# A change to a kernel

A Trainium2 kernel in Tile. Each change is traced through the code before it is run; then its result is given, and at the end why.

## The inputs

From the reference program:

~~~python
D_MODEL = 1024
BATCH = 1
SEQ = 1024
DEPTH = 1
N_META = 16
EPS = 1e-6
ATT_HEADS = 8
ATT_KV_HEADS = 2
ATT_GROUP = ATT_HEADS // ATT_KV_HEADS
HEAD_DIM = 64
WINDOW = 128
ATT_BLOCK = 128
ROPE_THETA = 10000.0
GLA_HEADS = 4
GLA_DK = 256
GLA_DV = 512
GLA_DK_HEAD = GLA_DK // GLA_HEADS
GLA_DV_HEAD = GLA_DV // GLA_HEADS
GLA_RANK = 16
GLA_TAU = 16.0
GLA_CHUNK = 16
D_FF = 2816
CONV_WIDTH = 3
ATT_Q = ATT_HEADS * HEAD_DIM
ATT_KV = ATT_KV_HEADS * HEAD_DIM
SPLIT_SIZES = (ATT_Q, ATT_KV, ATT_KV, GLA_DK, GLA_DK, GLA_DV, GLA_DV, GLA_RANK, D_MODEL, D_MODEL)
SPLIT_POINTS = tuple(int(s) for s in np.cumsum(SPLIT_SIZES)[:-1])
D_IN = int(sum(SPLIT_SIZES))
kernel_name = "hybrid_swa_sink_gla_convglu_block"
_first_inputs = setup_inputs
_narrow_inputs = setup_inputs
~~~

The reference program's inputs, by name, type and shape:

~~~text
x: float32 [1, 1024, 1024]
meta_tokens: float32 [16, 1024]
mix_norm: float32 [1, 1024]
w_in: float32 [1, 1024, 4368]
b_in: float32 [1, 4368]
w_alpha: float32 [1, 16, 256]
b_alpha: float32 [1, 256]
attn_sinks: float32 [1, 8]
gla_head_norm: float32 [1, 128]
w_proj_attn: float32 [1, 512, 1024]
w_proj_gla: float32 [1, 512, 1024]
w_out: float32 [1, 1024, 1024]
ffn_norm: float32 [1, 1024]
w_up: float32 [1, 1024, 5632]
conv_w: float32 [1, 3, 2816]
conv_b: float32 [1, 2816]
w_down: float32 [1, 2816, 1024]
final_norm: float32 [1024]
~~~

## The kernel

This version passes the check below.

~~~python
from contextlib import ExitStack
import concourse.bass as bass
import concourse.tile as tile
from concourse import mybir
from concourse.masks import make_identity
from concourse._compat import with_exitstack
F32 = mybir.dt.float32
F32R = mybir.dt.float32r
U8 = mybir.dt.uint8
I32 = mybir.dt.int32
AF = mybir.ActivationFunctionType
ALU = mybir.AluOpType
AX = mybir.AxisListType
PSUM = bass.MemoryType.PSUM
P = 128
D = 1024
KT = D // P
T = 1040
NM = 16
QS = 14
NQ = T - QS
NFF = 22
FF = 2816
EPS = 1e-6
NEG = -1.0e30
DECAY_MAX = 64.0
LAG = 2
PRB = (1, 1, 1, 1)
LEAD = 0
NPOS = 4
MA, MB = 2, 1
SPAN = 37
ATT = (1, 0, 2, 3, 4, 5, 6, 7, 8)
CF = 512
POOL_X = ()
CL = 8
AQ, AK, AV, GQ, GK, GV, GR, GL, GA, GB = 0, 512, 640, 768, 1024, 1280, 1792, 2304, 2320, 3344
TILES = [(0, NM)] + [(NM + P * i, P) for i in range(8)]
CH_ALL = [(0, 272), (272, 384), (656, 384)]
CH_Q = [(14, 258), (272, 384), (656, 384)]
CH_E = [(14, 342), (356, 342), (698, 342)]
CH_V = [(16, 340), (356, 342), (698, 342)]
LEVELS = (64, 32, 16, 8, 4, 2)
@with_exitstack
def hybrid_block(ctx, tc, x, meta, mix_norm, w_in, b_in, w_alpha, b_alpha, sinks, ghn,
                 w_pa, w_pg, w_out, ffn_norm, w_up, conv_w, conv_b, w_down, fnorm,
                 rope_c, rope_s, masks, out):
    nc = tc.nc
    pe, act, dve, pool, sp = nc.tensor, nc.scalar, nc.vector, nc.gpsimd, nc.sync
    x = x[0]
    w_in, w_up, w_down, w_out = w_in[0], w_up[0], w_down[0], w_out[0]
    w_pa, w_pg, w_alpha = w_pa[0], w_pg[0], w_alpha[0]
    out = out[0]
    def f32(ap):
        return ap.bitcast(F32)
    cp = ctx.enter_context(tc.tile_pool(name="cp", bufs=1))
    big = ctx.enter_context(tc.tile_pool(name="big", bufs=1))
    wp = ctx.enter_context(tc.tile_pool(name="wp", bufs=2))
    dp = ctx.enter_context(tc.tile_pool(name="dp", bufs=1, space=bass.MemoryType.DRAM))
    ps = ctx.enter_context(tc.tile_pool(name="ps", bufs=1, space=PSUM))
    PB = {"mm": 3, "s": 2, "pt": 1, "pv": 2}
    def bank(tag, name):
        return ps.tile([P, 512], F32, tag=tag, bufs=PB[tag], name=name)
    def split(st, hi, lo):
        act.copy(hi, st)
        dve.tensor_tensor(lo, st, f32(hi), ALU.subtract)
    def strip(parts, nk, name):
        st = wp.tile([P, KT, P], F32, tag="wst", name=f"st_{name}")
        hi = wp.tile([P, KT, P], F32R, tag="whi", name=f"hi_{name}")
        lo = wp.tile([P, KT, P], F32R, tag="wlo", name=f"lo_{name}")
        for d, s in parts(st):
            sp.dma_start(d, s)
        split(st[:, :nk], hi[:, :nk], lo[:, :nk])
        return hi, lo
    def cols(w, c0, nk):
        return lambda st: [(st[:, :nk], w[:, c0:c0 + P].rearrange("(k p) n -> p k n", p=P))]
    def dense(wt, rh, rl, nk, n, name):
        hi, lo = wt
        o = bank("mm", f"d_{name}")
        for k in range(nk):
            pe.matmul(o[:, :n], hi[:, k, :], rh(k), start=(k == 0), stop=False)
            pe.matmul(o[:, :n], hi[:, k, :], rl(k), start=False, stop=False)
            pe.matmul(o[:, :n], lo[:, k, :], rh(k), start=False, stop=(k == nk - 1))
        return o
    def rsqrt_act(dst, ms, tmp):
        act.activation(tmp, ms, AF.Sqrt, bias=eps_c[:ms.shape[0]], scale=1.0)
        dve.reciprocal(dst, tmp)
    def rsqrt_newton(y, x, t, ti):
        dve.tensor_scalar(x, x, EPS, None, ALU.add)
        dve.tensor_scalar(ti, x.bitcast(I32), 1, None, ALU.logical_shift_right)
        dve.tensor_scalar(y.bitcast(I32), ti, -1.0, 1597463007.0, ALU.mult, ALU.add)
        for _ in range(3):
            dve.tensor_tensor(t, y, y, ALU.mult)
            dve.scalar_tensor_tensor(t, t, -0.5, x, ALU.mult, ALU.mult)
            dve.scalar_tensor_tensor(y, t, 1.5, y, ALU.add, ALU.mult)
    eps_c = cp.tile([P, 1], F32, name="eps_c")
    pool.memset(eps_c, EPS)
    warm = cp.tile([P, 1], F32, name="warm")
    act.activation(warm, eps_c, AF.Sqrt)
    ident = cp.tile([P, P], F32, name="ident")
    make_identity(nc, ident)
    uh = big.tile([P, KT, T], F32R, tag="A", name="uh")
    ul = big.tile([P, KT, T], F32R, tag="B", name="ul")
    xs = [big.tile([P, 4, D], F32, tag=t, name=f"xs{t}") for t in ("C1", "C2")]
    keep = tc.alloc_tile_pool(name="keep", bufs=1)
    ks_ = [[keep.tile([P, T], F32R, name=f"ks{kv}{z}") for z in range(2)] for kv in range(2)]
    vs_ = [keep.tile([P, 10, P], F32R, name=f"vs{kv}") for kv in range(2)]
    gq = keep.tile([P, 2, T], F32, name="gq")
    gk = keep.tile([P, 2, T], F32, name="gk")
    ebl = keep.tile([P, 9, 2], F32, name="ebl")
    at0 = keep.tile([NM, 4, NM], F32, name="at0")
    y0 = keep.tile([P, 4, 2], F32, name="y0")
    gate_d = dp.tile([20 * P, NQ], F32, name="gate_d")
    gv_d = dp.tile([T, 512], F32, name="gv_d")
    early = tc.alloc_tile_pool(name="early", bufs=1)
    gbc = early.tile([P, D], F32, name="gbc")
    crow = early.tile([P, P], F32, name="crow")
    ccol = cp.tile([P, P], F32, name="ccol")
    bcol = ccol[:, 0:32]
    fcol = ccol[:, 32:40]
    cwb = ccol[:, 40:128].rearrange("p (t f) -> p t f", t=4)
    def const_load():
        rows = [(0, 4, 0, b_in[0, AQ:AQ + 256].rearrange("(j p) -> j p", p=64)),
                (0, 4, 64, b_in[0, AQ + 256:AQ + 512].rearrange("(j p) -> j p", p=64)),
                (4, 5, 0, b_in[0, AK:AK + P].rearrange("(j p) -> j p", p=P)),
                (5, 9, 0, b_in[0, GQ:GQ + 512].rearrange("(j p) -> j p", p=P)),
                (9, 13, 0, b_in[0, GR:GR + 512].rearrange("(j p) -> j p", p=P)),
                (13, 29, 0, b_in[0, GA:GA + 2048].rearrange("(j p) -> j p", p=P)),
                (29, 31, 0, b_alpha[0].rearrange("(j p) -> j p", p=P)),
                (31, 32, 0, ghn[0].rearrange("(j p) -> j p", p=P)),
                (32, 40, 0, ffn_norm[0].rearrange("(j p) -> j p", p=P)),
                (40, 106, 0, conv_w[0].rearrange("t (f p) -> (t f) p", p=P)),
                (106, 128, 0, conv_b[0].rearrange("(f p) -> f p", p=P))]
        for a, b, c, v in rows:
            sp.dma_start(crow[a:b, c:c + v.shape[1]], v)
    def const_turn():
        tp = bank("pt", "ctp")
        pe.transpose(tp[:, :P], crow, ident)
        dve.tensor_copy(ccol, tp[:, :P])
    mkf = cp.tile([P, P], F32, name="mkf")
    mkn = cp.tile([P, P], F32, name="mkn")
    mkt = early.tile([P, P], F32, name="mkt")
    mk = cp.tile([P, P], U8, name="mk")
    mu = cp.tile([P, P], U8, name="mu")
    m0f = early.tile([2, NM], F32, name="m0f")
    m0 = cp.tile([2, NM], U8, name="m0")
    ones_m = cp.tile([P, P], F32, name="ones_m")
    ones_r = cp.tile([P, 1], F32, name="ones_r")
    def mask_make():
        pool.memset(ones_m, 1.0 / D)
        pool.memset(ones_r, 1.0)
        for t, sh, cm, st, base in ((mkf, [P, P], -1, 1, 0), (mkt, [P, P], 1, -1, 0), (m0f, [2, NM], 1, -1, QS)):
            pool.memset(t, 1.0)
            pool.affine_select(out=t, in_=t, compare_op=ALU.is_ge, fill=0.0, base=base,
                               pattern=[[st, sh[1]]], channel_multiplier=cm)
        pool.tensor_scalar(mkn, mkf, -1.0, 1.0, ALU.mult, ALU.add)
        pool.tensor_copy(mk, mkt)
        pool.tensor_copy(mu, mkf)
        pool.tensor_copy(m0, m0f)
    def x_load(i):
        t0, n = TILES[i]
        sp.dma_start(xs[(i % 8) // 4][:n, i % 4], meta if i == 0 else x[t0 - NM:t0 - NM + n])
    junk = early.tile([P, D], F32, name="junk")
    def x_norm(i):
        t0, n = TILES[i]
        xt = xs[(i % 8) // 4][:n, i % 4]
        ss = early.tile([P, 3], F32, tag="ss", bufs=4, name=f"ss{i}")
        act.activation(junk[:n], xt, AF.Square, scale=1.0 / 32.0, accum_out=ss[:n, 0:1])
        rsqrt_act(ss[:n, 2:3], ss[:n, 0:1], ss[:n, 1:2])
        if i in POOL_X:
            pool.tensor_tensor(xt, xt, gbc[:n], ALU.mult)
            dve.tensor_scalar(xt, xt, ss[:n, 2:3], None, ALU.mult)
        else:
            dve.scalar_tensor_tensor(xt, xt, ss[:n, 2:3], gbc[:n], ALU.mult, ALU.mult)
    def x_turn(i):
        t0, n = TILES[i]
        xt = xs[(i % 8) // 4][:n, i % 4]
        for h in range(2):
            tp = bank("s" if h else "pv", f"tp{i}_{h}")
            for k in range(4):
                pe.transpose(tp[:, k * P:k * P + n], xt[:, (h * 4 + k) * P:(h * 4 + k + 1) * P],
                             ident[:n, :n])
            tv = tp.rearrange("p (k n) -> p k n", k=4)[:, :, :n]
            hv = uh[:, h * 4:h * 4 + 4, t0:t0 + n]
            act.copy(hv, tv)
            dve.tensor_tensor(ul[:, h * 4:h * 4 + 4, t0:t0 + n], tv, f32(hv), ALU.subtract)
    def ur(t, c0, n):
        return lambda k: t[:, k, c0:c0 + n]
    def qparts(j):
        def f(st):
            return [(st[:, :, hf * 64:hf * 64 + 64],
                     w_in[:, AQ + (j + 4 * hf) * 64:AQ + (j + 4 * hf) * 64 + 64].rearrange(
                         "(k p) n -> p k n", p=P)) for hf in range(2)]
        return f
    def pparts(i):
        def f(st):
            return [(st[hf * 64:hf * 64 + 64, 0:4],
                     w_pa[hf * 256:hf * 256 + 256, i * P:i * P + P].rearrange("(j p) n -> p j n", p=64))
                    for hf in range(2)] + \
                   [(st[:, 4:8], w_pg[:, i * P:i * P + P].rearrange("(k p) n -> p k n", p=P))]
        return f
    def gplan(a, b):
        return [(f"g{g}", cols(w_in, (GR + g * P) if g < 4 else (GA + (g - 4) * P), KT), KT) for g in range(a, b)]
    plan = [("q4", cols(w_in, AK, KT), KT)] + [(f"q{j}", qparts(j), KT) for j in range(4)]
    plan += [(f"gk{s}", cols(w_in, GK + s * P, KT), KT) for s in range(2)]
    plan += gplan(0, 4)
    plan += [(f"gq{s}", cols(w_in, GQ + s * P, KT), KT) for s in range(2)]
    plan += gplan(4, 20)
    plan += [(f"p{i}", pparts(i), KT) for i in range(KT)]
    for z in range(2):
        plan += [(f"wo{i}_{z}", cols(w_out, i * P, KT), KT) for i in range(KT)]
    for f in range(NFF):
        plan += [(f"ua{f}", cols(w_up, f * P, KT), KT), (f"uv{f}", cols(w_up, FF + f * P, KT), KT)]
    ready = []
    def fetch(m=2):
        while len(ready) < m and plan:
            nm, parts, nk = plan.pop(0)
            ready.append((nm, strip(parts, nk, nm)))
    def take(name):
        fetch(1 if name == "q4" else 2)
        nm, wt = ready.pop(0)
        assert nm == name, (nm, name)
        return wt
    def run(name, chunks, consume, between=lambda c0: None):
        wt = take(name)
        for c0, n in chunks:
            between(c0)
            consume(dense(wt, ur(uh, c0, n), ur(ul, c0, n), KT, n, f"{name}_{c0}"), c0, n)
    mask_make()
    x_load(0)
    x_load(1)
    act.dma_start(gbc, mix_norm[0].partition_broadcast(P))
    x_load(2)
    x_norm(0)
    x_norm(1)
    x_turn(0)
    x_norm(2)
    x_turn(1)
    fetch(1)
    for i in (3, 4, 5, 6, 7, 8):
        x_load(i)
        if i == CL:
            const_load()
    x_norm(3)
    x_turn(2)
    x_norm(4)
    cs = early.tile([P, T], F32, name="cs")
    sn = early.tile([P, T], F32, name="sn")
    c1 = None
    def x_more(c0):
        if c0 == 0:
            const_turn()
            x_norm(5)
            x_turn(3)
        elif c0 == 272:
            x_norm(6)
            x_turn(4)
            x_norm(7)
            x_turn(5)
            fetch(1)
        else:
            x_norm(8)
            for i in (6, 7, 8):
                x_turn(i)
            for b in range(4):
                sp.dma_start(cs[b * 32:b * 32 + 32], rope_c)
                sp.dma_start(sn[b * 32:b * 32 + 32], rope_s[(b % 2) * 32:(b % 2) * 32 + 32])
    for j in (4, 0, 1, 2, 3):
        isk = j == 4
        o0 = 0 if isk else QS
        rt = early.tile([P, T], F32, tag="rt", bufs=2, name=f"rt{j}")
        rs = early.tile([P, T], F32, tag="rs", bufs=1, name=f"rs{j}")
        run(f"q{j}", CH_ALL if isk else CH_Q,
            lambda o, c0, n: act.activation(rt[:, c0:c0 + n], o[:, :n], AF.Identity,
                                            bias=bcol[:, j:j + 1], scale=1.0),
            x_more if isk else lambda c0: None)
        if isk:
            c1 = big.tile([P, 4, NQ], F32, tag="C1", name="c1")
        for b in range(4):
            act.dma_start(rs[b * 32:b * 32 + 32, o0:], rt[(b ^ 1) * 32:(b ^ 1) * 32 + 32, o0:])
        pool.tensor_tensor(rs[:, o0:], rs[:, o0:], sn[:, o0:], ALU.mult)
        dve.tensor_tensor(rt[:, o0:], rt[:, o0:], cs[:, o0:], ALU.mult)
        if isk:
            dve.tensor_tensor(rt, rt, rs, ALU.add)
            for kv in range(2):
                r, ro = slice(kv * 64, kv * 64 + 64), slice(64 - kv * 64, P - kv * 64)
                kh, kl = ks_[kv]
                act.copy(kh[r], rt[r])
                dve.tensor_tensor(kl[r], rt[r], f32(kh[r]), ALU.subtract)
                act.copy(kh[ro], rt[r])
                pool.tensor_copy(kl[ro], f32(kl[r]))
        else:
            dve.tensor_tensor(c1[:, j, :], rt[:, o0:], rs[:, o0:], ALU.add)
    early.release()
    bgq8 = cp.tile([P, 2], F32, name="bgq8")
    dve.tensor_scalar(bgq8, bcol[:, 5:7], 0.125, None, ALU.mult)
    tm = tc.alloc_tile_pool(name="tm", bufs=1)
    btm = tm.tile([P, 656], F32, name="btm")
    act.dma_start(btm[:, 0:P], b_in[0, AV:AV + P].partition_broadcast(P))
    act.dma_start(btm[:, P:640], b_in[0, GV:GV + 512].partition_broadcast(P))
    act.dma_start(btm[:, 640:656], b_in[0, GL:GL + 16].partition_broadcast(P))
    wal = tm.tile([NM, 256], F32, name="wal")
    act.dma_start(wal, w_alpha)
    glT = tm.tile([NM, T], F32, name="glT")
    vp = tm.tile([P, P], F32, name="vp")
    pool.memset(vp, 0.0)
    def evac_gq(dst, bias, scale, s):
        return lambda o, c0, n: act.activation(dst[:, s, c0:c0 + n], o[:, :n], AF.Identity,
                                               bias=bias, scale=scale)
    def split_v(i, n, src):
        for kv in range(2):
            sv = src[:n, kv * 64:kv * 64 + 64]
            hi = vs_[kv][:n, i, kv * 64:kv * 64 + 64]
            lo = vs_[kv][:n, i, 64 - kv * 64:P - kv * 64]
            act.copy(hi, sv)
            pool.tensor_tensor(lo, sv, f32(hi), ALU.subtract)
    def tm_weights(hf):
        th = tm.tile([P, KT, 328], F32R, tag="th", name=f"th{hf}")
        tl = tm.tile([P, KT, 328], F32R, tag="tl", name=f"tl{hf}")
        for k in range(KT):
            st = tm.tile([P, 328], F32, tag="tst", bufs=2, name=f"tst{hf}_{k}")
            r = slice(k * P, k * P + P)
            if hf == 0:
                sp.dma_start(st[:, 0:P], w_in[r, AV:AV + P])
                sp.dma_start(st[:, P:328], w_in[r, GV:GV + 200])
            else:
                sp.dma_start(st[:, 0:312], w_in[r, GV + 200:GV + 512])
                sp.dma_start(st[:, 312:328], w_in[r, GL:GL + 16])
            split(st, th[:, k, :], tl[:, k, :])
        return th, tl
    def tm_run(hf, th, tl):
        for i, (t0, n) in enumerate(TILES):
            o = bank("mm", f"tm{hf}_{i}")
            for k in range(KT):
                a, b = uh[:, k, t0:t0 + n], ul[:, k, t0:t0 + n]
                pe.matmul(o[:n, :328], a, th[:, k, :], start=(k == 0), stop=False)
                pe.matmul(o[:n, :328], a, tl[:, k, :], start=False, stop=False)
                pe.matmul(o[:n, :328], b, th[:, k, :], start=False, stop=(k == KT - 1))
            tv = tm.tile([P, 328], F32, tag="tv", bufs=2, name=f"tv{hf}_{i}")
            dve.tensor_tensor(tv[:n], o[:n, :328], btm[:n, hf * 328:hf * 328 + 328], ALU.add)
            if hf == 0:
                split_v(i, n, tv)
                sp.dma_start(gv_d[t0:t0 + n, 0:200], tv[:n, P:328])
                if i == 0:
                    act.dma_start(vp[P - NM:], tv[:NM, :P])
            else:
                sp.dma_start(gv_d[t0:t0 + n, 200:512], tv[:n, 0:312])
                gp = bank("s", f"gp{i}")
                pe.transpose(gp[:NM, :n], tv[:n, 312:328], ident[:n, :n])
                act.copy(glT[:, t0:t0 + n], gp[:NM, :n])
    def gate(g, between=lambda c0: None):
        def consume(o, c0, n):
            ev = keep.tile([P, 342], F32, tag="ev", bufs=2, name=f"gev{g}_{c0}")
            act.activation(ev[:, :n], o[:, :n], AF.Silu if g < 4 else AF.Identity,
                           bias=bcol[:, 9 + g:10 + g], scale=1.0)
            sp.dma_start(gate_d[g * P:g * P + P, c0 - QS:c0 - QS + n], ev[:, :n])
        run(f"g{g}", CH_E, consume, between)
    w0 = tm_weights(0)
    run("gk0", CH_ALL, evac_gq(gk, bcol[:, 7:8], 1.0, 0))
    run("gk1", CH_ALL, evac_gq(gk, bcol[:, 8:9], 1.0, 1))
    for g in range(4):
        gate(g)
    run("gq0", CH_ALL, evac_gq(gq, bgq8[:, 0:1], 0.125, 0))
    tm_run(0, *w0)
    split_v(9, P, vp)
    w1 = tm_weights(1)
    run("gq1", CH_ALL, evac_gq(gq, bgq8[:, 1:2], 0.125, 1))
    tm_run(1, *w1)
    tb = tm.tile([P, KT * 328], F32R, tag="th", name="tb")
    tq = tm.tile([P, KT * 328], F32R, tag="tl", name="tq")
    la = f32(tb)[:, :2 * T].rearrange("p (s t) -> p s t", s=2)
    zt = f32(tq)[:, :2 * T].rearrange("p (s t) -> p s t", s=2)
    for s in range(2):
        ba = bcol[:, 29 + s:30 + s]
        for c0, n in CH_ALL:
            o = bank("s", f"z{s}_{c0}")
            pe.matmul(o[:, :n], wal[:, s * P:s * P + P], glT[:, c0:c0 + n], start=True, stop=True)
            dve.tensor_scalar(zt[:, s, c0:c0 + n], o[:, :n], ba, 0.0, ALU.add, ALU.min)
            act.activation(la[:, s, c0:c0 + n], o[:, :n], AF.Abs, bias=ba, scale=1.0)
    act.activation(la, la, AF.Exp, scale=-1.0)
    act.activation(la, la, AF.Ln, bias=1.0, scale=1.0)
    dve.tensor_tensor(la, zt, la, ALU.subtract)
    for s in range(2):
        for t0, n in TILES:
            v = la[:, s, t0:t0 + n]
            dve.tensor_tensor_scan(v, ones_r.broadcast_to([P, n]), v, 0.0, ALU.mult, ALU.add)
    def lasts(s):
        return [la[:, s, NM - 1:NM], la[:, s, NM:].rearrange("p (c n) -> p c n", n=P)[:, :, P - 1]]
    for s in range(2):
        l0, l1 = lasts(s)
        dve.tensor_copy(ebl[:, 0:1, s], l0)
        dve.tensor_copy(ebl[:, 1:9, s], l1)
    lr = tm.tile([P, 9, 2], F32, name="lr")
    dve.tensor_copy(lr, ebl)
    act.activation(ebl, ebl, AF.Exp, scale=1.0 / 16)
    at = big.tile([P, 8, 4, P], F32, tag="C2", name="at")
    pool.memset(at, 0.0)
    pool.memset(at0, 0.0)
    def grams(c, lq, lk):
        t0, n = TILES[c]
        dst = at0 if c == 0 else at[:, c - 1]
        for z in range(2):
            r = slice(z * 64, z * 64 + 64)
            o = bank("pv" if z else "s", f"gm{c}_{z}").rearrange("p (s m) -> p s m", s=4)
            for s in range(2):
                pe.matmul(o[:n, s, :n], lk(r, s), lq(r, s), start=True, stop=True)
            dve.copy_predicated(dst[:n, z * 2:z * 2 + 2, :], mu[:n, :n].unsqueeze(1).broadcast_to([n, 2, n]),
                                o[:n, 0:2, :n])
    def middle(c0, t0, nch, n):
        w = nch * n
        qk = f32(tq)[:, :4 * w].rearrange("p (z s t) -> p z s t", z=2, s=2)
        for s in range(2):
            bv = la[:, s, t0:t0 + w].rearrange("p (c n) -> p c n", n=n)
            dve.tensor_tensor(qk[:, 0, s].rearrange("p (c n) -> p c n", n=n), bv,
                              bv[:, :, n // 2 - 1:n // 2].broadcast_to([P, nch, n]), ALU.subtract)
        act.activation(qk[:, 1], qk[:, 0], AF.Exp, scale=-1.0 / 16)
        act.activation(qk[:, 0], qk[:, 0], AF.Exp, scale=1.0 / 16)
        dve.tensor_tensor(qk[:, 0], qk[:, 0], gq[:, :, t0:t0 + w], ALU.mult)
        pool.tensor_tensor(qk[:, 1], qk[:, 1], gk[:, :, t0:t0 + w], ALU.mult)
        for c in range(nch):
            grams(c0 + c, lambda r, s: qk[r, 0, s, c * n:c * n + n], lambda r, s: qk[r, 1, s, c * n:c * n + n])
    fl = tm.tile([P, 2], F32, name="fl")
    fi = tm.tile([1, 1], I32, name="fi")
    def flag_make():
        dve.tensor_reduce(fl[:, 0:1], lr.rearrange("p a b -> p (a b)"), AX.X, ALU.min)
        fp_ = bank("s", "flag")
        pe.transpose(fp_[:1, :P], fl[:, 0:1], ident)
        dve.tensor_reduce(fl[:1, 1:2], fp_[:1, :P], AX.X, ALU.min)
        dve.tensor_scalar(fi, fl[:1, 1:2], -16.0 * DECAY_MAX, None, ALU.is_lt)
    def mid_a(c0):
        if c0 == CH_E[MA][0]:
            middle(0, 0, 1, NM)
            middle(1, NM, 4, P)
    def mid_b(c0):
        if c0 == CH_E[MB][0]:
            flag_make()
            middle(5, NM + 4 * P, 4, P)
    gate(4)
    gate(5, mid_a)
    gate(6, mid_b)
    def levels(c, lmk):
        t0, n = TILES[c]
        b = la[:, :, t0:t0 + n]
        qc, kc = gq[:, :, t0:t0 + n], gk[:, :, t0:t0 + n]
        dst = at0 if c == 0 else at[:, c - 1]
        pool.memset(dst[:n], 0.0)
        def gram(lhs, qsl, oview, mask_i, m):
            mm = lmk[:n, mask_i * 64:mask_i * 64 + n // 2].rearrange("p (a m) -> p a m", m=m)
            for z in range(2):
                r = slice(z * 64, z * 64 + 64)
                o = bank("s", f"lg{c}_{mask_i}_{z}").rearrange("p (j m) -> p j m", j=4)
                for s in range(2):
                    pe.matmul(o[:n, s, :n // 2], lhs[r, s, :], qsl(r, s), start=True, stop=True)
                for s in range(2):
                    dve.copy_predicated(oview(z * 2 + s), mm,
                                        o[:n, s, :n // 2].rearrange("p (a m) -> p a m", m=m))
        for li, m in enumerate(LEVELS + (1,)):
            if m >= n:
                continue
            nb_ = n // (2 * m)
            e = tm.tile([P, 2, P], F32, tag="lv", bufs=1, name=f"lv{c}_{m}")
            bv = b.rearrange("p s (a m) -> p s a m", m=2 * m)
            ev = e[:, :, :n].rearrange("p s (a m) -> p s a m", m=2 * m)
            kv_ = kc.rearrange("p s (a m) -> p s a m", m=2 * m)
            qv_ = qc.rearrange("p s (a m) -> p s a m", m=2 * m)
            hi = 2 * m if m == 1 else m
            for s in range(2):
                rf = bv[:, s, :, hi - 1:hi].broadcast_to([P, nb_, m])
                pool.tensor_tensor(ev[:, s, :, :m], rf, bv[:, s, :, :m], ALU.subtract)
                pool.tensor_tensor(ev[:, s, :, m:], bv[:, s, :, m:], rf, ALU.subtract)
            act.activation(e[:, :, :n], e[:, :, :n], AF.Exp, scale=1.0 / 16)
            for s in range(2):
                pool.tensor_tensor(ev[:, s, :, :m], ev[:, s, :, :m], kv_[:, s, :, :m], ALU.mult)
                pool.tensor_tensor(ev[:, s, :, m:], ev[:, s, :, m:], (kv_ if m == 1 else qv_)[:, s, :, m:],
                                   ALU.mult)
            view = lambda z, q: dst[:n, z, :n].rearrange("p (a m) -> p a m", m=2 * m)[:, :, q]
            if m == 1:
                gram(kc, lambda r, s: qv_[r, s, :, 0:1], lambda z: view(z, slice(0, 1)), 6, 1)
                gram(e[:, :, :n], lambda r, s: qv_[r, s, :, 1:2], lambda z: view(z, slice(1, 2)), 7, 1)
            else:
                gram(e[:, :, :n], lambda r, s: ev[r, s, :, m:], lambda z: view(z, slice(m, 2 * m)), li, m)
    flag = nc.values_load(fi[0:1, 0:1], min_val=0, max_val=1)
    with tc.If(flag > 0):
        lmk = tm.tile([P, 512], U8, tag="lmk", name="lmk")
        lmf = tm.tile([P, 512], F32, tag="tv", bufs=2, name="lmf")
        sp.dma_start(lmf, masks)
        dve.tensor_copy(lmk, lmf)
        for c in range(9):
            levels(c, lmk)
    dq = f32(tq)[:, :2 * T].rearrange("p (s t) -> p s t", s=2)
    for s in range(2):
        act.activation(dq[:, s], la[:, s], AF.Exp, scale=1.0 / 16)
        dve.tensor_tensor(la[:, s, :NM], lr[:, 0, s:s + 1].broadcast_to([P, NM]), la[:, s, :NM], ALU.subtract)
        lc = la[:, s, NM:].rearrange("p (c n) -> p c n", n=P)
        dve.tensor_tensor(lc, lr[:, 1:, s].unsqueeze(2).broadcast_to([P, 8, P]), lc, ALU.subtract)
    for s in range(2):
        act.activation(la[:, s], la[:, s], AF.Exp, scale=1.0 / 16)
    pool.tensor_tensor(gk[:, 0], gk[:, 0], la[:, 0], ALU.mult)
    for s in range(2):
        dve.tensor_tensor(gq[:, s], gq[:, s], dq[:, s], ALU.mult)
    dve.tensor_tensor(gk[:, 1], gk[:, 1], la[:, 1], ALU.mult)
    tm.release()
    mix = tc.alloc_tile_pool(name="mix", bufs=1)
    snk = mix.tile([P, 8], F32, name="snk")
    snk8 = mix.tile([P, 8], F32, name="snk8")
    act.dma_start(snk, sinks[0].partition_broadcast(P))
    dve.tensor_scalar(snk8, snk, 8.0, None, ALU.mult)
    def attn(i, kv):
        t0, n = (QS, 2) if i == 0 else TILES[i]
        q0 = t0 - QS
        nk = NM if i == 0 else P
        r, ro = slice(kv * 64, kv * 64 + 64), slice(64 - kv * 64, P - kv * 64)
        kh, kl = ks_[kv]
        qs = mix.tile([P, 4, P], F32R, tag="qs", bufs=2, name=f"qs{i}_{kv}")
        qv = c1[r, :, q0:q0 + n]
        act.copy(qs[r, :, :n], qv)
        dve.tensor_tensor(qs[ro, :, :n], qv, f32(qs[r, :, :n]), ALU.subtract)
        yield
        sm = mix.tile([P, 4, P], F32, tag="sm", bufs=2, name=f"sm{i}_{kv}")
        smv = sm[:n, :, :nk]
        if i < 2:
            pool.memset(sm[:n], NEG)
        for hp in range(2):
            o = bank("s", f"s{i}_{kv}_{hp}").rearrange("p (j m) -> p j m", j=2)
            if i == 0:
                k0, k1, oc = 0, NM, 0
            elif i == 1:
                k0, k1, oc = 0, NM + P, P - NM
            else:
                k0, k1, oc = t0 - P, t0 + P, 0
            for jj in range(2):
                j = hp * 2 + jj
                ov = o[:n, jj, oc:oc + k1 - k0]
                pe.matmul(ov, qs[:, j, :n], kh[:, k0:k1], start=True, stop=False)
                pe.matmul(ov, qs[:, j, :n], kl[:, k0:k1], start=False, stop=True)
            hs = slice(hp * 2, hp * 2 + 2)
            if i == 0:
                dve.copy_predicated(sm[:n, hs, :NM], m0[:n].unsqueeze(1).broadcast_to([n, 2, NM]), o[:n, :, :NM])
            else:
                act.copy(sm[:, hs, oc:P], o[:, :, oc:P])
                dve.copy_predicated(sm[:, hs, :], mk[:, :P].unsqueeze(1).broadcast_to([P, 2, P]),
                                    o[:, :, P:2 * P])
        st4 = mix.tile([P, 8, 4], F32, tag="st4", bufs=2, name=f"st4_{i}_{kv}")
        mx, nb, sm4, es, rc = (st4[:n, z, :] for z in range(5))
        sk = slice(kv * 4, kv * 4 + 4)
        dve.tensor_reduce(mx, smv, AX.X, ALU.max)
        dve.tensor_tensor(mx, mx, snk8[:n, sk], ALU.max)
        dve.tensor_scalar(nb, mx, -0.125, None, ALU.mult)
        dve.tensor_tensor(es, snk[:n, sk], nb, ALU.add)
        for j in range(4):
            act.activation(sm[:n, j, :nk], sm[:n, j, :nk], AF.Exp, bias=nb[:, j:j + 1], scale=0.125,
                           accum_out=sm4[:, j:j + 1])
        act.activation(es, es, AF.Exp)
        dve.tensor_tensor(rc, sm4, es, ALU.add)
        dve.reciprocal(rc, rc)
        dve.tensor_tensor(smv, smv, rc.unsqueeze(2).broadcast_to([n, 4, nk]), ALU.mult)
        yield
        pt = bank("pt", f"pt{i}_{kv}")
        ptv = pt.rearrange("p (j m) -> p j m", j=4)[:nk, :, :n]
        for j in range(4):
            pe.transpose(pt[:nk, j * P:j * P + n], sm[:n, j, :nk], ident[:n, :n])
        hf, lf, pr1, pr3 = [mix.tile([P, 4, P], F32R, tag=f"pr{z}", bufs=PRB[z], name=f"pr{z}_{i}_{kv}") for z in range(4)]
        hv, lv = hf[:nk, :, :n], lf[:nk, :, :n]
        act.copy(hv, ptv)
        dve.tensor_tensor(lv, ptv, f32(hv), ALU.subtract)
        if i == 0:
            blocks = [(0, hv), (0, lv)]
        else:
            mb, mn = mkf.unsqueeze(1).broadcast_to([P, 4, P]), mkn.unsqueeze(1).broadcast_to([P, 4, P])
            dve.tensor_tensor(pr1, f32(hf), mn, ALU.mult)
            pool.tensor_tensor(pr3, f32(lf), mn, ALU.mult)
            dve.tensor_tensor(hf, f32(hf), mb, ALU.mult)
            pool.tensor_tensor(lf, f32(lf), mb, ALU.mult)
            vi = 9 if i == 1 else i - 1
            blocks = [(i, hf), (vi, pr1), (vi, pr3), (i, lf)]
        yield
        pv = bank("pv", f"pv{i}_{kv}").rearrange("p (j m) -> p j m", j=4)[:, :, :n]
        for bi, (vi, a) in enumerate(blocks):
            pe.matmul(pv, vs_[kv][:nk, vi, :], a, start=(bi == 0), stop=(bi == len(blocks) - 1))
        yt = mix.tile([P, 4, P], F32, tag="yt", bufs=1, name=f"yt{i}_{kv}")
        act.copy(yt[r, :, :n], pv[ro])
        dve.tensor_tensor(c1[r, :, q0:q0 + n], pv[r], yt[r, :, :n], ALU.add)
    state = [None]
    def gla(c):
        t0, n = TILES[c]
        a = at0 if c == 0 else at[:, c - 1]
        gvt = mix.tile([P, 512], F32, tag="gvt", bufs=2, name=f"gvt{c}")
        sp.dma_start(gvt[:n], gv_d[t0:t0 + n])
        grt = mix.tile([P, 4, P], F32, tag="grt", bufs=1, name=f"grt{c}")
        j0 = QS if c == 0 else 0
        q0 = t0 + j0 - QS
        sp.dma_start(grt[:, :, :n - j0], gate_d[0:4 * P, q0:q0 + n - j0].rearrange("(h p) n -> p h n", p=P))
        yield
        if c < 8:
            tp = bank("pt", f"gtp{c}")
            for s in range(2):
                pe.transpose(tp[:n, s * P:s * P + P], gk[:, s, t0:t0 + n], ident)
            ktm = mix.tile([P, 256], F32, tag="ktm", bufs=1, name=f"ktm{c}")
            act.copy(ktm[:n], tp[:n, :256])
        on = mix.tile([P, 512], F32, tag="on", bufs=1, name=f"on{c}")
        sq = mix.tile([P, 512], F32, tag="osq", bufs=1, name=f"osq{c}")
        ms = mix.tile([P, 4, 4], F32, tag="ms", bufs=2, name=f"ms{c}")
        mi = mix.tile([P, 4], I32, tag="mi", bufs=2, name=f"mi{c}")
        onv = on.rearrange("p (s z d) -> p s z d", s=2, z=2)
        for z in range(2):
            r = slice(z * 64, z * 64 + 64)
            ob = bank("pv", f"go{c}_{z}").rearrange("p (s d) -> p s d", s=4)
            for s in range(2):
                h = 2 * s + z
                pe.matmul(ob[:n, s, :], a[:n, z * 2 + s, :n], gvt[:n, h * P:h * P + P], start=True, stop=(c == 0))
                if c:
                    pe.matmul(ob[:n, s, :], gq[r, s, t0:t0 + n], state[0][r, s, :], start=False, stop=True)
            act.copy(onv[:n, :, z, :], ob[:n, 0:2, :])
        yield
        if c < 8:
            sd = bank("s", f"sd{c}")
            for h in range(4):
                r = slice((h % 2) * 64, (h % 2) * 64 + 64)
                pe.matmul(sd[r, (h // 2) * P:(h // 2) * P + P], ktm[:n, h * 64:h * 64 + 64],
                          gvt[:n, h * P:h * P + P], start=True, stop=True)
            new = mix.tile([P, 2, P], F32, tag="state", bufs=2, name=f"state{c}")
            if c == 0:
                act.copy(new, sd[:, :256].rearrange("p (s m) -> p s m", s=2))
            else:
                for s in range(2):
                    dve.scalar_tensor_tensor(new[:, s, :], state[0][:, s, :], ebl[:, c, s:s + 1],
                                             sd[:, s * P:s * P + P], ALU.mult, ALU.add)
            state[0] = new
        act.activation(sq[:n], on[:n], AF.Square, scale=float(P) ** -0.5)
        dve.tensor_reduce(ms[:n, 0], sq[:n].rearrange("p (h d) -> p h d", h=4), AX.X, ALU.add)
        rsqrt_newton(ms[:n, 1], ms[:n, 0], ms[:n, 2], mi[:n])
        dve.tensor_tensor(on[:n].rearrange("p (h d) -> p h d", h=4), on[:n].rearrange("p (h d) -> p h d", h=4),
                          ms[:n, 1].unsqueeze(2).broadcast_to([n, 4, P]), ALU.mult)
        yield
        ot = bank("pt", f"got{c}").rearrange("p (h m) -> p h m", h=4)
        for h in range(4):
            pe.transpose(ot[:, h, :n], on[:n, h * P:h * P + P], ident[:n, :n])
        dve.scalar_tensor_tensor(y0 if c == 0 else at[:, c - 1], ot[:, :, j0:n], bcol[:, 31:32],
                                 grt[:, :, :n - j0], ALU.mult, ALU.mult)
    at_side = [(i, attn(i, kv)) for i in ATT for kv in range(2)]
    gl_side = [(c, gla(c)) for c in range(9)]
    todo = [*at_side[:2 * LEAD]]
    rest, gs = at_side[2 * LEAD:], gl_side[:]
    while rest or gs:
        k = -(-len(rest) // max(len(gs), 1))
        todo += rest[:k] + gs[:1]
        rest, gs = rest[k:], gs[1:]
    live, done = [], set()
    slot = [0, 0]
    total, span = len(todo), SPAN
    def between(c0=0):
        for it in list(live):
            if (slot[0] - it[1]) % LAG == 0 and next(it[0], "end") == "end":
                live.remove(it)
                done.add(it[2])
        slot[0] += 1
        while slot[1] < total and slot[1] * span < slot[0] * total:
            g = todo[slot[1]][1]
            slot[1] += 1
            next(g)
            live.append((g, slot[0], slot[1] - 1))
    yh, yl = uh[:, :, QS:], ul[:, :, QS:]
    def split_y(dh, dl, src):
        act.copy(dh, src)
        dve.tensor_tensor(dl, src, f32(dh), ALU.subtract)
    def split_z(z):
        t0, n = CH_E[z]
        v = slice(t0 - QS, t0 - QS + n)
        split_y(yh[:, 0:4, v], yl[:, 0:4, v], c1[:, :, v])
        if z == 0:
            split_y(yh[:, 4:8, 0:2], yl[:, 4:8, 0:2], y0)
        a, b = (max(v.start - 2, 0), v.stop - 2)
        while a < b:
            c, e = a // P, min(b, (a // P + 1) * P)
            w = slice(a + 2, e + 2)
            split_y(yh[:, 4:8, w], yl[:, 4:8, w], at[:, c, :, a - c * P:e - c * P])
            a = e
    zs = [0, 1, 2]
    def last(c0):
        between(c0)
        if zs and c0 > CH_E[zs[0]][0]:
            t0, n = CH_E[zs[0]]
            if all(k in done for k, (i, _) in enumerate(todo) if TILES[i][0] < t0 + n):
                split_z(zs.pop(0))
    for g in range(7, 20):
        gate(g, last if g == 19 else between)
    while live or slot[1] < total:
        between()
    while zs:
        split_z(zs.pop(0))
    mix.release()
    keep.release()
    p2 = tc.alloc_tile_pool(name="p2", bufs=1)
    mh = [big.tile([P, 4, NQ], F32R, tag=t, name=f"mh{t}") for t in ("C1", "C2")]
    ml = p2.tile([P, KT, NQ], F32R, name="ml")
    hT = p2.tile([P, KT, NQ], F32, name="hT")
    def x_in(i):
        t0, n = TILES[i]
        xt = p2.tile([P, D], F32, tag="xt", bufs=1, name=f"x2_{i}")
        j0 = QS if i == 0 else 0
        sp.dma_start(xt[:n], meta if i == 0 else x[t0 - NM:t0 - NM + n])
        for h in range(2):
            tp = bank("s", f"tx{i}_{h}").rearrange("p (k n) -> p k n", k=4)
            for k in range(4):
                pe.transpose(tp[:, k, :n], xt[:n, (h * 4 + k) * P:(h * 4 + k + 1) * P], ident[:n, :n])
            act.copy(hT[:, h * 4:h * 4 + 4, t0 + j0 - QS:t0 + n - QS], tp[:, :, j0:n])
    for i in range(KT):
        hi, lo = take(f"p{i}")
        if i:
            x_in(i)
        for t0, n in CH_E:
            c0 = t0 - QS
            ms_ = []
            for gi in range(2):
                sg = p2.tile([P, 342], F32, tag=f"sg{gi}", bufs=2, name=f"sg{gi}_{i}_{c0}")
                g = 4 + gi * 8 + i
                sp.dma_start(sg[:, :n], gate_d[g * P:g * P + P, c0:c0 + n])
                act.activation(sg[:, :n], sg[:, :n], AF.Sigmoid)
                o = dense((hi[:, gi * 4:gi * 4 + 4], lo[:, gi * 4:gi * 4 + 4]), lambda k: yh[:, gi * 4 + k, c0:c0 + n], lambda k: yl[:, gi * 4 + k, c0:c0 + n],
                          4, n, f"pj{gi}_{i}_{c0}")
                dve.tensor_tensor(sg[:, :n], sg[:, :n], o[:, :n], ALU.mult)
                ms_.append(sg)
            pool.tensor_tensor(ms_[0][:, :n], ms_[0][:, :n], ms_[1][:, :n], ALU.add)
            mv = mh[i // 4][:, i % 4, c0:c0 + n]
            act.copy(mv, ms_[0][:, :n])
            dve.tensor_tensor(ml[:, i, c0:c0 + n], ms_[0][:, :n], f32(mv), ALU.subtract)
    x_in(0)
    x_in(8)
    sqa = [p2.tile([P, 342], F32, tag=f"sq{z}", bufs=1, name=f"sqa{z}") for z in range(3)]
    def wout(i, wt, zs):
        for z in zs:
            t0, n = CH_E[z]
            c0 = t0 - QS
            o = dense(wt, lambda k: mh[k // 4][:, k % 4, c0:c0 + n], lambda k: ml[:, k, c0:c0 + n], KT, n,
                      f"wo{i}_{c0}")
            hv = hT[:, i, c0:c0 + n]
            dve.tensor_tensor(hv, hv, o[:, :n], ALU.add)
            if i == 0:
                act.activation(sqa[z][:, :n], hv, AF.Square)
            else:
                sq = p2.tile([P, 342], F32, tag="sg0", bufs=2, name=f"sq{i}_{z}")
                act.activation(sq[:, :n], hv, AF.Square)
                pool.tensor_tensor(sqa[z][:, :n], sqa[z][:, :n], sq[:, :n], ALU.add)
    u2h = big.tile([P, KT, NQ], F32R, tag="A", name="u2h")
    u2l = big.tile([P, KT, NQ], F32R, tag="B", name="u2l")
    def norm2(z):
        t0, n = CH_E[z]
        c0 = t0 - QS
        ac = sqa[z]
        o = bank("s", f"n2_{z}")
        pe.matmul(o[:, :n], ones_m, ac[:, :n], start=True, stop=True)
        act.activation(ac[:, :n], o[:, :n], AF.Sqrt, bias=eps_c, scale=1.0)
        dve.reciprocal(ac[:, :n], ac[:, :n])
        for i in range(KT):
            ut = p2.tile([P, 342], F32, tag="sg1", bufs=2, name=f"ut{z}_{i}")
            dve.scalar_tensor_tensor(ut[:, :n], hT[:, i, c0:c0 + n], fcol[:, i:i + 1], ac[:, :n],
                                     ALU.mult, ALU.mult)
            act.copy(u2h[:, i, c0:c0 + n], ut[:, :n])
            (dve if i % 2 else pool).tensor_tensor(u2l[:, i, c0:c0 + n], ut[:, :n], f32(u2h[:, i, c0:c0 + n]),
                                                   ALU.subtract)
    for zs in ((0, 1), (2,)):
        for i in range(KT):
            wout(i, take(f"wo{i}_{zs[0] // 2}"), zs)
        if zs == (0, 1):
            norm2(0)
            norm2(1)
    ha = [big.tile([P, 4, D], F32, tag=t, name=f"ha{t}") for t in ("C1", "C2")]
    for i in range(8):
        if i == NPOS:
            norm2(2)
        for h in range(2):
            tp = bank(("pt", "pv", "s", "pv")[(2 * i + h) % 4] if i < NPOS else "pv" if h else "pt", f"th{i}_{h}")
            for k in range(4):
                pe.transpose(tp[:, k * P:k * P + P], hT[:, h * 4 + k, 2 + i * P:2 + i * P + P], ident)
            (dve.tensor_copy if h else act.copy)(ha[i // 4][:, i % 4, h * 512:h * 512 + 512], tp)
    p2.release()
    fp = tc.alloc_tile_pool(name="fp", bufs=1)
    G = 2
    def up(f):
        wa, wv = take(f"ua{f}"), take(f"uv{f}")
        av = fp.tile([P, NQ], F32, tag="av", bufs=1, name=f"av{f}")
        cv = fp.tile([P, NQ], F32, tag="cv", bufs=2, name=f"cv{f}")
        gh = fp.tile([P, D], F32R, tag="gh", bufs=3, name=f"gh{f}")
        gl = fp.tile([P, D], F32R, tag="gl", bufs=3, name=f"gl{f}")
        def part_a(z):
            t0, n = CH_E[z]
            c0 = t0 - QS
            o = dense(wa, lambda k: u2h[:, k, c0:c0 + n], lambda k: u2l[:, k, c0:c0 + n], KT, n, f"ua{f}_{c0}")
            act.copy(av[:, c0:c0 + n], o[:, :n])
            act.activation(cv[:, c0:c0 + n], o[:, :n], AF.Identity, bias=cwb[:, 3, f:f + 1], scale=cwb[:, 2, f:f + 1])
            c1_, e = max(c0, 2), c0 + n
            w = cv[:, c1_:e]
            dve.scalar_tensor_tensor(w, av[:, c1_ - 1:e - 1], cwb[:, 1, f:f + 1], w, ALU.mult, ALU.add)
            dve.scalar_tensor_tensor(w, av[:, c1_ - 2:e - 2], cwb[:, 0, f:f + 1], w, ALU.mult, ALU.add)
            act.activation(w, w, AF.Gelu_apprx_tanh)
        def part_v(z):
            t0, n = CH_V[z]
            c0 = t0 - QS
            w = cv[:, c0:c0 + n]
            o = dense(wv, lambda k: u2h[:, k, c0:c0 + n], lambda k: u2l[:, k, c0:c0 + n], KT, n, f"uv{f}_{c0}")
            dve.tensor_tensor(w, w, o[:, :n], ALU.mult)
            act.copy(gh[:, c0 - 2:c0 - 2 + n], w)
            dve.tensor_tensor(gl[:, c0 - 2:c0 - 2 + n], w, f32(gh[:, c0 - 2:c0 - 2 + n]), ALU.subtract)
        for p, z in (((0, 0), (0, 1), (1, 0), (1, 1), (0, 2), (1, 2)) if f == 0 else
                     ((0, 0), (0, 1), (0, 2), (1, 0), (1, 1), (1, 2))):
            (part_v if p else part_a)(z)
        st = wp.tile([P, KT, P], F32, tag="wst", name=f"std{f}").rearrange("p k n -> p (k n)")
        sp.dma_start(st, w_down[f * P:f * P + P])
        dh = fp.tile([P, D], F32R, tag="dh", bufs=3, name=f"dh{f}")
        dl = fp.tile([P, D], F32R, tag="dl", bufs=3, name=f"dl{f}")
        split(st, dh, dl)
        return gh, gl, dh, dl
    def final(i, fs):
        hv = ha[i // 4][:, i % 4, :]
        fo = fp.tile([P, NQ], F32, tag="cv" if i % 2 else "fo", bufs=2, name=f"fo{i}")
        dve.tensor_tensor(fs[:, 2:3], fs[:, 0:1], fs[:, 1:2], ALU.add)
        rsqrt_act(fs[:, 3:4], fs[:, 2:3], fs[:, 4:5])
        if i == 7:
            for c in range(0, D, 512):
                dve.scalar_tensor_tensor(fo[:, c:c + 512], hv[:, c:c + 512], fs[:, 3:4], fbc[:, c:c + 512],
                                         ALU.mult, ALU.mult)
                sp.dma_start(out[i * P:i * P + P, c:c + 512], fo[:, c:c + 512])
            return
        act.activation(fo[:, CF:D], hv[:, CF:], AF.Identity, scale=fs[:, 3:4])
        pool.tensor_tensor(fo[:, CF:D], fo[:, CF:D], fbc[:, CF:], ALU.mult)
        dve.scalar_tensor_tensor(fo[:, :CF], hv[:, :CF], fs[:, 3:4], fbc[:, :CF], ALU.mult, ALU.mult)
        sp.dma_start(out[i * P:i * P + P], fo[:, :D])
    def down(grp, gn, last):
        held = None
        for i in range(8):
            hv = ha[i // 4][:, i % 4, :]
            for h in range(2):
                o = bank("pv" if h else "s", f"dn{gn}_{i}_{h}")
                hs = slice(h * 512, h * 512 + 512)
                ts = slice(i * P, i * P + P)
                for gi, (gh, gl, dh, dl) in enumerate(grp):
                    pe.matmul(o, gh[:, ts], dh[:, hs], start=(gi == 0), stop=False)
                    pe.matmul(o, gh[:, ts], dl[:, hs], start=False, stop=False)
                    pe.matmul(o, gl[:, ts], dh[:, hs], start=False, stop=(gi == len(grp) - 1))
                dve.tensor_tensor(hv[:, hs], hv[:, hs], o, ALU.add)
                if last:
                    if h == 0:
                        jk = fp.tile([P, NQ], F32, tag="av", bufs=1, name=f"jk2_{i}")
                        fs = fp.tile([P, 5], F32, tag="fs", bufs=2, name=f"fs{i}")
                    act.activation(jk[:, hs], hv[:, hs], AF.Square, scale=1.0 / 32.0, accum_out=fs[:, h:h + 1])
            if last:
                if held:
                    final(*held)
                held = (i, fs)
        if last:
            final(*held)
    fbc = fp.tile([P, D], F32, name="fbc")
    act.dma_start(fbc, fnorm.partition_broadcast(P))
    for f0 in range(0, NFF, G):
        grp = [up(f) for f in range(f0, f0 + G)]
        down(grp, f0, f0 + G >= NFF)
    fp.release()
_INS = ['x', 'meta_tokens', 'mix_norm', 'w_in', 'b_in', 'w_alpha', 'b_alpha', 'attn_sinks', 'gla_head_norm',
        'w_proj_attn', 'w_proj_gla', 'w_out', 'ffn_norm', 'w_up', 'conv_w', 'conv_b', 'w_down', 'final_norm']
_OUTS = [((1, 1024, 1024), 'float32')]
def _constants():
    import numpy as np
    inv = (10000.0 ** (-np.arange(32) / 32.0)).astype(np.float32)
    ang = (np.arange(T, dtype=np.float32)[:, None] * inv[None, :]).astype(np.float32).astype(np.float64)
    cos = np.ascontiguousarray(np.cos(ang).T.astype(np.float32))
    sin = np.sin(ang).T.astype(np.float32)
    sin2 = np.ascontiguousarray(np.concatenate([-sin, sin], 0))
    r = np.arange(P)
    masks = np.zeros((P, 8 * 64), np.float32)
    for li, m in enumerate(LEVELS):
        second = r[(r // m) % 2 == 1]
        masks[:, li * 64:li * 64 + 64] = ((r[:, None] // (2 * m) == second[None, :] // (2 * m))
                                          & ((r[:, None] // m) % 2 == 0))
    even, odd = r[0::2], r[1::2]
    masks[:, 6 * 64:7 * 64] = r[:, None] == even[None, :]
    masks[:, 7 * 64:8 * 64] = (r[:, None] == odd[None, :]) | (r[:, None] == odd[None, :] - 1)
    return {"rope_c": cos, "rope_s": sin2, "masks": masks}
def kernel(**inputs):
    import numpy as _np
    import concourse.bacc as _bacc
    import concourse.tile as _tile
    from concourse import mybir as _mybir
    from concourse.bass_utils import run_bass_kernel_spmd as _run
    nc = _bacc.Bacc("TRN2", target_bir_lowering=False, num_devices=1)
    arrays, args = {}, []
    named = [(n, _np.ascontiguousarray(inputs[n])) for n in _INS] + list(_constants().items())
    for name, a in named:
        arrays[f"in_{name}_dram"] = a
        args.append(nc.dram_tensor(f"in_{name}_dram", a.shape, _mybir.dt.from_np(a.dtype), kind="ExternalInput").ap())
    for i, (shape, dtype) in enumerate(_OUTS):
        dt = _mybir.dt.from_np(_np.dtype(dtype))
        args.append(nc.dram_tensor(f"out_{i}_dram", shape, dt, kind="ExternalOutput").ap())
    with _tile.TileContext(nc) as tc:
        hybrid_block(tc, *args)
    r = _run(nc, [arrays], core_ids=[0])
    got = tuple(r.results[0][f"out_{i}_dram"] for i in range(len(_OUTS)))
    return got[0]
~~~

## The check

Each version is built for the chip and then run in the instruction-level simulator with its race detector on. The run must end, and the outputs must be finite and agree with the reference within bounds. A version can fail by a data race, a semaphore race, a deadlock, NaN or inf, wrong values, a read of memory that it has not written, or a refusal by the build. The simulator fills memory that was never written with NaN and refuses most reads of bytes that still belong to an earlier tile. Tile gives a tile its slot at its first write; tiles of one tag take their slots in the order in which the code first writes them, while other ready work may be reordered; a deadlock over slots is found when the kernel is built.

## Change 1, to the kernel above

~~~diff
--- before.py
+++ after.py
@@ -24,7 +24,7 @@
 EPS = 1e-6
 NEG = -1.0e30
 DECAY_MAX = 64.0
-LAG = 2
+LAG = 3
 PRB = (1, 1, 1, 1)
 LEAD = 0
 NPOS = 4
@@ -511,12 +511,12 @@
         nk = NM if i == 0 else P
         r, ro = slice(kv * 64, kv * 64 + 64), slice(64 - kv * 64, P - kv * 64)
         kh, kl = ks_[kv]
-        qs = mix.tile([P, 4, P], F32R, tag="qs", bufs=2, name=f"qs{i}_{kv}")
+        qs = mix.tile([P, 4, P], F32R, tag="qs", bufs=3, name=f"qs{i}_{kv}")
         qv = c1[r, :, q0:q0 + n]
         act.copy(qs[r, :, :n], qv)
         dve.tensor_tensor(qs[ro, :, :n], qv, f32(qs[r, :, :n]), ALU.subtract)
         yield
-        sm = mix.tile([P, 4, P], F32, tag="sm", bufs=2, name=f"sm{i}_{kv}")
+        sm = mix.tile([P, 4, P], F32, tag="sm", bufs=3, name=f"sm{i}_{kv}")
         smv = sm[:n, :, :nk]
         if i < 2:
             pool.memset(sm[:n], NEG)
@@ -586,7 +586,7 @@
         a = at0 if c == 0 else at[:, c - 1]
         gvt = mix.tile([P, 512], F32, tag="gvt", bufs=2, name=f"gvt{c}")
         sp.dma_start(gvt[:n], gv_d[t0:t0 + n])
-        grt = mix.tile([P, 4, P], F32, tag="grt", bufs=1, name=f"grt{c}")
+        grt = mix.tile([P, 4, P], F32, tag="grt", bufs=2, name=f"grt{c}")
         j0 = QS if c == 0 else 0
         q0 = t0 + j0 - QS
         sp.dma_start(grt[:, :, :n - j0], gate_d[0:4 * P, q0:q0 + n - j0].rearrange("(h p) n -> p h n", p=P))
~~~

### Trace

1. The hunks.
   - `LAG = 2` becomes 3. This alters the test `(slot[0] - it[1]) % LAG` in `between`, and so the code order of all `attn`/`gla` stages.
   - Tag `qs` in pool `mix`: 2 to 3 slots of 2048 B.
   - Tag `sm`: 2 to 3 slots of 2048 B.
   - Tag `grt`: 1 to 2 slots of 2048 B.
   - Tags `on`, `osq`, `ktm`, `yt` and `pr0..3` keep one slot. PSUM `pt` keeps 1 bank, and `pv` and `s` keep 2.

2. Space while `mix` is open, with each tile padded to 32 B.
   - cp: five 512 B tiles, `mk` and `mu` at 128 each, and five small ones at 32 = 2976.
   - big: 2·33280 + 2·16416 = 99392.
   - wp: 2·3·4096 = 24576.
   - keep: ks 16640, vs 10240, gq/gk 16640, ebl 96, at0 256, y0 32, ev 2·1376 = 46656.
   - mix: snk pair 64, qs 6144, sm 6144, st4 256, pr 8192, yt 2048, gvt 4096, grt 4096, ktm 1024, on 2048, osq 2048, ms and mi 192, state 2048 = 38400.
   - The total is 212000. The Trainium skill's SBUF page leaves about 208 KiB, which is 212992. It fits with about 800 B spare.

3. Start slots. `slot[1] * span < slot[0] * total` with 37 and 27 starts item k at S = floor(37k/27)+1. `todo` is two attn, one gla, repeated. So k0, k1 start at 1, 2; G0 at 3; k3, k4 at 5, 6; G1 at 7; k6, k7 at 9, 10; G2 at 11; G3 at 16; the last gla (k26) at 36. Each item runs stage 1 at its start, then stages 2, 3, 4 in the calls where `slot[0]` is S, S+3, S+6. Before the change these were S, S+2, S+4.

4. Does the recurrent state still arrive in order? `state[0] = new` is in stage 3, at S+3. G1 reads it in stage 2 at 7, against G0's stage 3 at 6. The middle gap is 16−11 = 5, and the last gla's stage 2 is at 36 against 32+3 = 35. Every gap is at least 4, so the Python value is the right one.

5. Do the widened tags cover their lives? `qs` is written in stage 1 and last read in stage 2, and `sm` runs from stage 2 to stage 3. `grt` runs from S to S+6 and the next starts 4 slots later, so two are alive and two slots exist. `gvt` is last read at S+3, so two slots suffice. `ktm` is written at S and read at S+3, before the next write at S+4 or later.

6. Does one slot of `on` suffice? `act.copy(onv[:n, :, z, :], ob[:n, 0:2, :])` writes it at S, and `pe.transpose(ot[:, h, :n], on[:n, ...` reads it at S+6. G1 writes its `on` at 7 while G0's transposes come at 9. Formerly G0's stage 4 and G1's stage 2 shared slot 7, with G0 first in `live`. Now G1's copy must wait for code written later. That alone is no cycle, since other ready work may move ahead. What G0's transposes need decides it.

7. The code order from the printed loop is:
   - 4: k0.3
   - 5: k1.3, k3.2
   - 6: G0.3, k4.2
   - 7: k0.4, G1.2
   - 8: k1.4, k3.3
   - 9: G0.4, k4.3, k6.2

   The single `pt` bank is first written in the order k0, k1, gtp1 (7), k3 (8), got0 (9). So got0 waits until k3's `pt` has been read out by `act.copy(hv, ptv)` and the `lv` subtraction.

8. k3's copy writes `hf`, tag `pr0`, with `PRB` 1. Its predecessor is k1's `hf`, last read by k1.4's `pe.matmul(pv, vs_[kv][:nk, vi, :], a, ...)`. k1 is block 1, so its `blocks` list does use `hf`. k3 therefore needs k1.4's matmuls to run.

9. k1.4 needs a `pv` bank. That tag's order is pv k0 (7), go1_0, go1_1 (7), pv k1 (8), with two banks. When k1's turn comes, both banks hold go1_0 and go1_1, and one is freed only by G1's copies into `on`.

10. G1's copies wait for G0.4's transposes (step 6). Those wait for k3's `pt`, which waits for `pr0`, which waits for k1.4, which waits for a `pv` bank, which waits for G1's copies. The loop closes. Reordering cannot open it, since every link is either a slot's release or the first-write order of one tag. At LAG 2 the first link led to earlier code, because G0.4 preceded G1.2 in code.

11. Weighing: space fits, the state order holds, and the three widened tags suffice. The slot cycle through `on`, `pt`, `pr0` and `pv` stands on every schedule, and the build would find it before any simulation. The forecast is deadlock.

Verdict before the run: it deadlocks (chance of passing: 4 in 100).

### Result

The version deadlocked.

~~~text
DeadlockException: Deadlock detected!
Tile grt2_4601 (needed by I-4602, InstDMACopy from kernel.py::592) is waiting for a slot of tag 'grt' of pool 'mix' (bufs=2); all of that tag's slots are held by grt0_4072, grt1_4329.
Tile on1_4372 (needed by I-4381, InstTensorCopy from kernel.py::613) is waiting for a slot of tag 'on' of pool 'mix' (bufs=1); all of that tag's slots are held by on0_4113.
Tile pv1_1_4416 (needed by I-4417, InstMatmult from kernel.py::579) is waiting for a slot of tag 'pv' of pool 'ps' (bufs=2); all of that tag's slots are held by go1_0_4376, go1_1_4382.
Tile pr0_0_0_4429 (needed by I-4433, InstTensorCopy from kernel.py::564) is waiting for a slot of tag 'pr0' of pool 'mix' (bufs=1); all of that tag's slots are held by pr0_1_1_4204.
Tile got0_4472 (needed by I-4473, InstMatmult from kernel.py::637) is waiting for a slot of tag 'pt' of pool 'ps' (bufs=1); all of that tag's slots are held by pt0_0_4424.
Tile gvt4_5197 (needed by I-5198, InstDMACopy from kernel.py::588) is waiting for a slot of tag 'gvt' of pool 'mix' (bufs=2); all of that tag's slots are held by gvt2_4599, gvt3_4917.
Tile sm3_0_4765 (needed by I-4771, InstTensorCopy from kernel.py::540) is waiting for a slot of tag 'sm' of pool 'mix' (bufs=3); all of that tag's slots are held by sm0_1_4300, sm2_0_4489, sm2_1_4571.
Tile qs5_0_5273 (needed by I-5274, InstTensorCopy from kernel.py::516) is waiting for a slot of tag 'qs' of pool 'mix' (bufs=3); all of that tag's slots are held by qs3_1_4793, qs4_0_4993, qs4_1_5073.
Tile hi_p2_6701 (needed by I-6706, InstTensorCopy from kernel.py::65) is waiting for a slot of tag 'whi' of pool 'wp' (bufs=2); all of that tag's slots are held by hi_p0_6356, hi_p1_6582.
Tile st_p4_6966 (needed by I-6969, InstDMACopy from kernel.py::72) is waiting for a slot of tag 'wst' of pool 'wp' (bufs=2); all of that tag's slots are held by st_p2_6700, st_p3_6833.
[cut]
~~~

## Trying a fix

Step 10 found the loop: `on1` waits for `on0`, `pv1_1` for `go1_0` and `go1_1`, `pr0_0_0` for `pr0_1_1`, `got0` for `pt0_0`. A second `on` slot cuts it. Its 2048 B exceed the spare of about 800 B, so `sq` shares tag `yt`.

~~~diff
--- before.py
+++ after.py
@@ -598,6 +598,6 @@
             ktm = mix.tile([P, 256], F32, tag="ktm", bufs=1, name=f"ktm{c}")
             act.copy(ktm[:n], tp[:n, :256])
-        on = mix.tile([P, 512], F32, tag="on", bufs=1, name=f"on{c}")
-        sq = mix.tile([P, 512], F32, tag="osq", bufs=1, name=f"osq{c}")
+        on = mix.tile([P, 512], F32, tag="on", bufs=2, name=f"on{c}")
+        sq = mix.tile([P, 512], F32, tag="yt", bufs=1, name=f"osq{c}")
         ms = mix.tile([P, 4, 4], F32, tag="ms", bufs=2, name=f"ms{c}")
         mi = mix.tile([P, 4], I32, tag="mi", bufs=2, name=f"mi{c}")
~~~

`on` lives from S to S+6, and the second next gla writes at S+8 or later, so two slots suffice. `sq` and `yt` each end within the stage that writes them. The total stays 212000 B. The remaining risk is `pr0`, still one slot and awaiting later code; every `pv` or `yt` predecessor of that code appears to need only earlier `pt` tiles. Chance of passing: 90 in 100.

The patched version passed the check.

The pass confirms that the second `on` slot, with `sq` moved to tag `yt`, leaves no ring and still fits; it was not run on a chip. It cures the fault for the check and keeps every hunk of the change. It gives up one overlap: `sq` of a `gla` stage and `yt` of an `attn` stage now take turns in one slot. The third slots of `qs` and `sm` were not tested alone.

## Why change 1 failed

The deciding rule is Tile's, and the check states it: a slot goes out at the first write, in code order within a tag. Before the change, `LAG = 2` put stage 4 of `gla(0)` and stage 2 of `gla(1)` in the same call, with `gla(0)` first in `live`. That order protected the single `on` slot, while `pr0` already relied on code written later.

On a chip. The build stops while the instructions are being ordered, so no program exists and nothing reaches a chip.

The trace in hindsight. Steps 6 to 10 decided it, and they hold but for the start of two lists in steps 7 and 9: the wait on `on`, the slot listing, and the chain through `pt`, `pr0` and `pv`. The space total of 212000 B recounts too, and the patched version keeps it, since one 2048 B slot moved from `osq` to `on`. Step 7 says the `pt` bank "is first written in the order k0, k1, gtp1 (7), k3 (8), got0 (9)": `gtp0` comes earlier, at slot 3. Step 9 says "That tag's order is pv k0 (7)": `go0_0` and `go0_1` come first, at slot 3. Neither omission touches the ring. The waits on `qs`, `sm`, `gvt` and `grt` in the message are likely downstream of it.

To carry over. When a change delays the stages of interleaved generators, list the new code order and check each tag: with n slots, see whether the nth next tile's first write now precedes the last reader of the current tile. Such a wait is no ring by itself, so follow that reader's own slot waits, through tags that the change leaves alone too.
